# A change to a kernel

A Trainium2 kernel in Tile for eight cores. Each change is traced through the code before it is run; then its result is given, and at the end why.

## The inputs

From the reference program:

~~~python
D_MODEL = 1024
BATCH = 1
SEQ = 2048
DEPTH = 2
N_MIXERS = 2
CONV_K = 4
EPS = 1e-6
M_INNER = 2 * D_MODEL
M_HEADS = 4
M_DV = M_INNER // M_HEADS
M_DK = M_DV // 2
M_CHUNK = 64
R_WIDTH = 3 * D_MODEL // 2
R_BLOCKS = 8
R_BS = R_WIDTH // R_BLOCKS
LRU_C = 8.0
N_A = (DEPTH + 1) // 2
N_B = DEPTH // 2
kernel_name = "hybrid_mlstm_rglru_trunk"
_drawn_inputs = setup_float32
def setup_float32(seed: int = 0) -> dict:
    key = jax.random.key(0)
    ks = iter(jax.random.split(key, 32))
    nrm = lambda shape, scale: jax.random.normal(next(ks), shape, jnp.float32) * scale
    i_w = 3 * M_INNER + 2 * M_HEADS
    lam_u = jax.random.uniform(next(ks), (N_B, R_WIDTH), jnp.float32, 0.9, 0.999)
    sig = lam_u ** (1.0 / LRU_C)
    b_f = jnp.broadcast_to(jnp.linspace(3.0, 6.0, M_HEADS, dtype=jnp.float32), (N_A, M_HEADS))
    return {
        "x": nrm((BATCH, SEQ, D_MODEL), 1.0),
        "ln_g": 1.0 + nrm((DEPTH, D_MODEL), 0.05),
        "final_g": 1.0 + nrm((D_MODEL,), 0.05),
        "m_w_in": nrm((N_A, D_MODEL, i_w), D_MODEL ** -0.5),
        "m_conv_w": nrm((N_A, CONV_K, M_INNER), CONV_K ** -0.5),
        "m_conv_b": nrm((N_A, M_INNER), 0.02),
        "m_w_q": nrm((N_A, M_HEADS, M_DV, M_DK), M_DV ** -0.5),
        "m_w_k": nrm((N_A, M_HEADS, M_DV, M_DK), M_DV ** -0.5),
        "m_w_v": nrm((N_A, M_HEADS, M_DV, M_DV), M_DV ** -0.5),
        "m_b_i": nrm((N_A, M_HEADS), 0.1),
        "m_b_f": b_f + nrm((N_A, M_HEADS), 0.1),
        "m_norm_w": 1.0 + nrm((N_A, M_INNER), 0.05),
        "m_skip": 1.0 + nrm((N_A, M_INNER), 0.05),
        "m_w_out": nrm((N_A, M_INNER, D_MODEL), M_INNER ** -0.5),
        "r_w_in": nrm((N_B, D_MODEL, 2 * R_WIDTH), D_MODEL ** -0.5),
        "r_conv_w": nrm((N_B, CONV_K, R_WIDTH), CONV_K ** -0.5),
        "r_conv_b": nrm((N_B, R_WIDTH), 0.02),
        "r_w_a": nrm((N_B, R_BLOCKS, R_BS, R_BS), R_BS ** -0.5),
        "r_b_a": nrm((N_B, R_WIDTH), 0.02),
        "r_w_x": nrm((N_B, R_BLOCKS, R_BS, R_BS), R_BS ** -0.5),
        "r_b_x": nrm((N_B, R_WIDTH), 0.02),
        "r_lam": jnp.log(sig / (1.0 - sig)),
        "r_w_out": nrm((N_B, R_WIDTH, D_MODEL), R_WIDTH ** -0.5),
    }
def setup_float32(seed=0):
    import zlib
    import numpy as np
    out = dict(_drawn_inputs(seed))
    spreads = {}
    factors = {'m_conv_b': 3.146,
     'm_b_i': 200.0,
     'm_skip': 3.378,
     'r_b_a': 52.608,
     'r_b_x': 23.994,
     'm_norm_w': 3.182}
    for name, (base, spread) in spreads.items():
        noise = np.random.default_rng([zlib.crc32(name.encode()), seed]).standard_normal(out[name].shape)
        drawn = base * np.exp(spread * noise) if base else spread * noise
        out[name] = __import__('jax').numpy.asarray(drawn.astype(out[name].dtype))
    for name, factor in factors.items():
        out[name] = (out[name] * factor).astype(out[name].dtype)
    return out
def setup_inputs():
    return {k: jnp.asarray(v).astype(jnp.bfloat16) for k, v in setup_float32(0).items()}
~~~

## The kernel

This version passes the check below. Parts that the changes do not touch are left out, as marked.

~~~python
import numpy as np
import ml_dtypes
from concourse import mybir
import concourse.bass as bass
from concourse.libnrt import PhysicalAddress, get_dma_mask_from_physical
from concourse.replica_groups import logical_to_physical_core_id
BF = mybir.dt.bfloat16
F32 = mybir.dt.float32
AL = mybir.AluOpType
AF = mybir.ActivationFunctionType
AX = mybir.AxisListType
PSUM = bass.MemoryType.PSUM
GROUPS = [list(range(8))]
EPS = 1e-6
NEG = -1e30
def input_shard_spec():
    return {"x": (None, ("core_a", "core_b", "hbm"), None)}
def kernel(tc, ins, outs):
    nc = tc.nc
    V, S, G, PE, SY = nc.vector, nc.scalar, nc.gpsimd, nc.tensor, nc.sync
    out = outs[0]
    x = ins["x"]
    tblv = np.zeros((8, 128, 137), np.float32)
    for p in range(8):
        tblv[p, :, 0] = 1.0 if p > 0 else 0.0
        tblv[p, :, 1 + p] = 1.0
        tblv[p, p // 2, 9:] = 1.0
# ... lines 28 to 40 left out
    ET = mybir.EngineType
    ORD = {ET.PE, ET.Activation, ET.DVE, ET.Pool}
    ctxs = []
    def pool(name, bufs, space=None):
        p = tc.tile_pool(name=name, bufs=bufs, space=space) if space is not None else tc.tile_pool(name=name, bufs=bufs)
        ctxs.append(p)
        return p.__enter__()
    cp = pool("const", 1)
    wpool = pool("wts", 5)
# ... lines 50 to 54 left out
    def ps(name, cols=512):
        return pmm.tile([128, 512], F32, name=name, tag="mm")
    def xchg(out_ap, in_ap, **kw):
        with tc.collective(replica_groups=GROUPS, shared_outs=[out_ap], sems=1) as cc:
            inc = cc.remote_dma_broadcast_einops(out_ap, in_ap, remote_sem=cc.sems[0], **kw)
            cc.wait_inc(cc.sems[0], inc, acquire=[out_ap])
            return cc.last_trigger
    xt = act.tile([128, 2, 1024], BF, name="xt")
    ident = cp.tile([128, 128], BF, name="ident")
    pr = cp.tile([128, 2, 128], BF, name="pr")
    tbl = cp.tile([128, 137], F32, name="tbl")
    wgt = cp.tile([128, 8, 8], BF, name="wgt")
    wg2 = cp.tile([128, 8, 36], BF, name="wg2")
    bif = cp.tile([4, 2], BF, name="bif")
    cstt = cp.tile([128, 128], F32, name="cstt")
    selt = cp.tile([68, 524], BF, name="selt")
    gbf = cp.tile([128, 1024], BF, name="gbf")
    lg = cp.tile([16, 128], BF, name="lg")
    SY.dma_start(out=xt[:, 0, :], in_=x[0, 0:128, :])
    S.dma_start(out=xt[:, 1, :], in_=x[0, 128:256, :])
    S.dma_start(out=ident[:], in_=id_d[:, :])
    def ploads(eng, col, items):
        r0 = 0
        for a, n in items:
            a = a.rearrange("j (t p) -> (j t) p", p=128) if len(a.shape) == 2 else a.rearrange("(t p) -> t p", p=128)
            eng.dma_start(out=pr[r0:r0 + n, col, :], in_=a)
            r0 += n
    SY.dma_start(out=lg[:], in_=ins["ln_g"].rearrange("j (t p) -> (j t) p", p=128))
# ... lines 83 to 87 left out
    G.dma_start(out=tbl[:], in_=tbl_d[bass.ds(pid, 1), :, :].rearrange("o p f -> p (o f)"))
    def wload(src, shape, nm, split=2, tag=None, eng=None, after=None):
        t = act.tile(shape, BF, name=nm, tag=tag) if tag else wpool.tile(shape, BF, name=nm, tag="w")
        if after is not None:
            V.tensor_copy(t[:, 0::shape[1] // split, 0:1], after.unsqueeze(1).broadcast_to((128, split, 1)))
        n = shape[1] // split
        for i in range(split):
            (eng or SY).dma_start(out=t[:, i * n:(i + 1) * n, :], in_=src[:, i * n:(i + 1) * n, :])
        return t
    win = ins["m_w_in"][0]
    def winchunk(base, j, nm, split=2):
        return wload(win[:, base + j * 512: base + (j + 1) * 512].rearrange("(k p) f -> p k f", p=128), [128, 8, 512], nm, split)
    wo0 = winchunk(4096, 0, "wo", 4)
    wxm = [winchunk(0, 0, "wxm", 4)]
    SY.dma_start(out=selt[:], in_=sel_d[:, :])
    SY.dma_start(out=cstt[:], in_=cst_d[:, :])
    wxm.append(winchunk(0, 1, "wxm", 4))
    wxm.append(winchunk(0, 2, "wxm", 4))
    SY.dma_start(out=gbf[:], in_=ins["final_g"][:].partition_broadcast(128))
    mhalf = cp.tile([128, 4], F32, name="mhalf")
    V.memset(mhalf[:], -0.5)
    ones = cp.tile([128, 4], BF, name="ones")
    V.memset(ones[:], 1.0)
    onesf = cp.tile([4, 256], F32, name="onesf")
    V.memset(onesf[:], 1.0)
    def sumsq(xin, ss, c, n, dve=False):
        if dve:
            V.scalar_tensor_tensor(u1[:, 0, 0:n], xin, 1.0, xin, AL.mult, AL.mult, accum_out=ss[:, c:c + 1])
        else:
            junk = tmp.tile([128, 1024], BF, name="junk", tag="junk", bufs=1)
            S.activation(junk[:, 0:n], xin, AF.Square, accum_out=ss[:, c:c + 1])
    def rfinish(ss, parts):
        if parts == 2:
            V.tensor_tensor(ss[:, 0:1], ss[:, 0:1], ss[:, 3:4], AL.add)
        V.tensor_scalar(ss[:, 1:2], ss[:, 0:1], 1.0 / 1024, EPS, AL.mult, AL.add)
        G.tensor_tensor(ss[:, 2:3], ss[:, 1:2], mhalf[:, 0:1], AL.pow)
        return ss[:, 2:3]
    def transp8(src):
        p = ptr.tile([128, 8, 128], BF, name="ptrt", tag="tr")
        for k in range(8):
            PE.transpose(p[:, k, :], src[:, k * 128:(k + 1) * 128], ident[:])
        return p
    prm = cp.tile([128, 112], F32, name="prm")
    lgT = cp.tile([128, 16], F32, name="lgT")
    def params1():
        p = ptr.tile([128, 8, 128], BF, name="ptrt", tag="tr")
        PE.transpose(p[:, 0, 0:112], pr[0:112, 0, :], ident[0:112, 0:112])
        V.tensor_copy(prm[:], p[:, 0, 0:112])
    p = ptr.tile([128, 8, 128], BF, name="ptrt", tag="tr")
    PE.transpose(p[:, 0, 0:16], lg[:], ident[0:16, 0:16])
    V.tensor_copy(lgT[:], p[:, 0, 0:16])
    def cw(j, t):
        return prm[:, j * 16 + t: 1 + j * 16 + t]
    def gT(l):
        return lgT[:, 8 * l:8 * l + 8].unsqueeze(2).broadcast_to((128, 8, 128))
    uT = act.tile([128, 8, 260], BF, name="uT", tag="U")
    u1 = act.tile([128, 2, 1024], BF, name="u1")
    scs = []
    with tc.manual_schedule(engines={ET.Activation}):
        for t in range(2):
            ss = tmp.tile([128, 4], F32, name="ss", tag="ss", bufs=4)
            sumsq(xt[:, t, :], ss, 0, 1024, dve=t == 0)
            scs.append(rfinish(ss, 1))
        ploads(S, 0, ((ins["m_conv_w"][0], 64), (ins["m_conv_b"][0], 16), (ins["m_norm_w"][0], 16), (ins["m_skip"][0], 16)))
        ploads(S, 1, ((ins["r_conv_w"][0], 48), (ins["r_conv_b"][0], 12), (ins["r_b_a"][0], 12), (ins["r_b_x"][0], 12), (ins["r_lam"][0], 12)))
    for t in range(2):
        V.tensor_scalar(u1[:, t, :], xt[:, t, :], scs[t], None, AL.mult)
        p = transp8(u1[:, t, :])
        for c in range(2):
            ks = slice(4 * c, 4 * c + 4)
            V.tensor_tensor(uT[:, ks, 4 + t * 128: 4 + (t + 1) * 128], p[:, ks, :], gT(0)[:, ks, :], AL.mult)
    h0_s = act.tile([128, 8, 3], BF, name="h0_s")
    h0_r = act.tile([128, 8, 24], BF, name="h0_r")
    V.tensor_copy(h0_s[:], uT[:, :, 257:260])
    xchg(h0_r[:], h0_s[:].rearrange("p a b -> p (a b)"), repeat="R p f -> S p R f")
    o2 = act.tile([128, 2, 2048], BF, name="o2", tag="O")
    oth = {}
    def o_mm(j, w, tt):
        p = ps("po")
        for k in range(8):
            PE.matmul(p[:], lhsT=uT[:, k, 4 + tt * 128: 4 + (tt + 1) * 128], rhs=w[:, k, :], start=k == 0, stop=k == 7)
        return p
    def o_th(j, tt, p):
        th5 = tmp.tile([128, 512], F32, name="th5", tag="th5", bufs=2)
        oth[j, tt] = th5
        S.activation(th5[:], p[:], AF.Tanh, scale=0.5)
    def o_fin(j, tt, p):
        V.tensor_scalar(o2[:, tt, j * 512:(j + 1) * 512], oth[j, tt][:], 1.0, None, AL.add)
    def ochunk(j, w, tts):
        for tt in tts:
            p = ps("po")
            for k in range(8):
                PE.matmul(p[:], lhsT=uT[:, k, 4 + tt * 128: 4 + (tt + 1) * 128], rhs=w[:, k, :], start=k == 0, stop=k == 7)
            th5 = tmp.tile([128, 512], F32, name="th5", tag="th5", bufs=2)
            S.activation(th5[:], p[:], AF.Tanh, scale=0.5)
            V.tensor_scalar(o2[:, tt, j * 512:(j + 1) * 512], th5[:], 1.0, None, AL.add)
    ochunk(0, wo0, [0])
    G.tensor_scalar(uT[:, :, 1:4], h0_r[:, bass.ds((pid + 7) % 8, 1), :].rearrange("p o (a b) -> p (o a) b", a=8), tbl[:, 0:1], None, AL.mult)
    with tc.manual_schedule(engines={ET.Activation, ET.PE}):
        V.tensor_copy(wg2[:, :, 0:4], wgt[:, :, 0:4])
        V.tensor_copy(wg2[:, :, 32:36], wgt[:, :, 4:8])
        pg = psm.tile([128, 512], F32, name="pg", tag="sm")
        for k in range(8):
            PE.matmul(pg[0:36, 0:256], lhsT=wg2[:, k, :], rhs=uT[:, k, 4:260], start=k == 0, stop=k == 7)
        gt = act.tile([4, 10, 260], F32, name="gt", tag="G")
        bff = cp.tile([4, 2], F32, name="bff")
        V.tensor_copy(bff[:], bif[:])
        IR, FP, LF, FC, GG, MM, NM, NMT, WL, EM = (gt[:, i, 0:256] for i in range(10))
        V.tensor_scalar(FP, pg[32:36, 0:256], bff[:, 1:2], None, AL.add)
        S.activation(LF, FP, AF.Abs)
        S.activation(LF, LF, AF.Exp, scale=-1.0)
        S.activation(LF, LF, AF.Ln, bias=1.0)
# ... lines 200 to 204 left out
        sc_s = act.tile([128, 2], F32, name="sc_s")
        sc_r = act.tile([128, 8, 2], F32, name="sc_r")
# ... lines 207 to 211 left out
        prm2 = cp.tile([128, 96], F32, name="prm2")
        p = ptr.tile([128, 8, 128], BF, name="ptrt", tag="tr")
        PE.transpose(p[:, 0, 0:96], pr[0:96, 1, :], ident[0:96, 0:96])
        V.tensor_copy(prm2[:], p[:, 0, 0:96])
        lamt = cp.tile([128, 6, 12], F32, name="lamt")
        hb = cp.tile([128, 24], F32, name="hb")
        V.tensor_scalar(hb[:], prm2[:, 60:84], 0.5, None, AL.mult)
        S.activation(lamt[:, 0, :], prm2[:, 84:96], AF.Abs)
        S.activation(lamt[:, 0, :], lamt[:, 0, :], AF.Exp, scale=-1.0)
    xchg(sc_r[:], sc_s[:], repeat="R p f -> S p R f")
    m_all = act.tile([4, 9], F32, name="m_all")
    V.memset(m_all[:], 0.0)
    sm4 = act.tile([4, 64], F32, name="sm4")
    g3 = act.tile([68, 256], F32, name="g3", tag="PG")
    G.memset(g3[:], 0.0)
    g3b = act.tile([68, 260], BF, name="g3b")
    G.memset(g3b[:], 0.0)
    mid = act.tile([4, 260], BF, name="mid")
    def gsplit():
        hi, r, m = g3b[0:4, 0:257], gt[:, 8, 0:257], mid[:, 0:257]
        V.tensor_copy(hi, gt[:, 6, 0:257])
        V.tensor_tensor(r, gt[:, 6, 0:257], hi, AL.subtract)
        V.tensor_copy(m, r)
        V.tensor_tensor(g3b[64:68, 0:257], r, m, AL.subtract)
        V.tensor_copy(g3b[32:36, 0:257], m)
# ... lines 237 to 250 left out
    def gexps():
        S.activation(sm4[:, 16:24], sm4[:, 8:16], AF.Exp)
        S.activation(g3[32:36, :], GG, AF.Exp, bias=gt[:, 6, 255:256])
        S.activation(g3[64:68, :], NMT, AF.Exp)
    xmb = act.tile([128, 16, 260], BF, name="xmb", tag="A")
    xc = act.tile([128, 16, 256], BF, name="xc", tag="X")
    yc = act.tile([128, 8, 256], F32, name="yc", tag="KK")
    def xmtile(t):
        j, i = t // 4, t % 4
        if j == 3 and i == 0:
            wxm.append(winchunk(0, 3, "wxm"))
        p = ps("pxm")
        for k in range(8):
            PE.matmul(p[:, 0:259], lhsT=wxm[j][:, k, i * 128:(i + 1) * 128], rhs=uT[:, k, 1:260], start=k == 0, stop=k == 7)
        S.activation(xmb[:, t, 1:260], p[:, 0:259], AF.Copy)
        G.tensor_scalar(yc[:, t % 8, :], xmb[:, t, 1:257], cw(0, t), prm[:, 64 + t:65 + t], AL.mult, AL.add)
    def xmtap(t, jj):
        if 0 <= t < 16:
            V.scalar_tensor_tensor(yc[:, t % 8, :], xmb[:, t, 1 + jj:257 + jj], cw(jj, t), yc[:, t % 8, :], AL.mult, AL.add)
    def xmsilu(t):
        S.activation(xc[:, t, :], yc[:, t % 8, :], AF.Silu)
    v = act.tile([128, 2, 2048], BF, name="v", tag="Vv")
    wv = {}
    def vtile(h, tt):
        hp, h2 = h // 2, h % 2
        if hp not in wv:
            wv[hp] = wload(ins["m_w_v"][0, 2 * hp:2 * hp + 2].rearrange("h (k p) f -> p (h k) f", p=128), [128, 8, 512], "wv")
        p = ps("pv")
        for k in range(4):
            PE.matmul(p[:], lhsT=xmb[:, 4 * h + k, 4 + tt * 128: 4 + (tt + 1) * 128], rhs=wv[hp][:, h2 * 4 + k, :], start=k == 0, stop=k == 3)
        S.activation(v[:, tt, h * 512:(h + 1) * 512], p[:], AF.Copy)
    gtk = act.tile([128, 32], F32, name="gtk")
    selp = cp.tile([68, 136], BF, name="selp")
    G.memset(selp[:], 0.0)
    g3r = act.tile([68, 256], F32, name="g3r", tag="CA")
    g3s = act.tile([68, 3, 256], BF, name="g3s", tag="C")
# ... lines 287 to 300 left out
    def ptks():
        ptk = psm.tile([128, 512], F32, name="ptk", tag="sm")
        for st in range(2):
            for b in range(3):
                PE.matmul(ptk[:, st * 12:st * 12 + 12], lhsT=g3s[:, b, st * 128:(st + 1) * 128], rhs=selt[:, 512:524], start=b == 0, stop=b == 2)
        PE.matmul(ptk[:, 24:32], lhsT=selp[:, 0:128], rhs=dsp, start=True, stop=True)
        V.tensor_copy(gtk[:], ptk[:, 0:32])
    def gs(st, h): return gtk[:, st * 12 + h: st * 12 + h + 1]
    def wl(st, h): return gtk[:, st * 12 + 4 + h: st * 12 + 5 + h]
    def em(tt): return gtk[:, tt * 12 + 8: tt * 12 + 12]
    dcol = gtk[:, 24:32]
    diag = act.tile([128, 48, 128], BF, name="diag", tag="DG")
    def dg(c0, c1):
        for c in range(c0, c1):
            G.tensor_scalar(diag[:, c, :], ident[:], prm2[:, c:c + 1], None, AL.mult)
    Wx = act.tile([128, 4096], BF, name="Wx", tag="W")
# ... lines 317 to 319 left out
    minb = act.tile([128, 4], F32, name="minb")
    wxs = {}
    def wexp_mm(h):
        p = psm.tile([128, 512], F32, name="pE", tag="sm")
        PE.matmul(p[:, 0:257], lhsT=selt[:, 128 * h:128 * (h + 1)], rhs=g3b[:, 0:257], start=True, stop=True)
        wxs[h] = p
    def wexp_s(h):
        p = wxs[h]
        V.tensor_copy(minb[:, h:h + 1], p[:, 256:257])
        tw = tmp.tile([128, 256], F32, name="tw", tag="junk", bufs=1)
        for c in range(2):
            V.scalar_tensor_tensor(tw[:, c * 128:(c + 1) * 128], p[:, c * 128:(c + 1) * 128], gs(c, h), cstt[:, 0:128], AL.add, AL.add)
        S.activation(Ab[:, h, :], p[:, 0:256], AF.Exp, bias=minb[:, h:h + 1])
        S.activation(Wt[:, h, 128:256], p[:, 128:256], AF.Exp, bias=gs(0, h))
        S.activation(Wt[:, h, :].rearrange("p (a b) -> p a b", b=128)[:, 0:3:2, :], tw[:].rearrange("p (a b) -> p a b", b=128), AF.Exp)
    with tc.manual_schedule(engines=ORD | {ET.SP}):
        nsil = 0
        def taps(t):
            xmtap(t, 1)
            xmtap(t - 1, 2)
            xmtap(t - 2, 3)
# ... lines 341 to 384 left out
    kk_ = act.tile([128, 2, 2048], BF, name="kk_", tag="KK")
    kT = kk_[:, 0, :].rearrange("p (a b) -> p a b", a=8)
    kw = kk_[:, 1, :].rearrange("p (a b) -> p a b", a=2)
    qq_ = act.tile([128, 2, 2048], BF, name="qq_", tag="QQ")
    qT = qq_[:, 0, :].rearrange("p (a b) -> p a b", a=8)
    qa = qq_[:, 1, :].rearrange("p (a b) -> p a b", a=8)
    cs = act.tile([128, 8, 520], BF, name="cs", tag="B")
    cr = act.tile([128, 8, 520], BF, name="cr", tag="C")
    V.memset(cs[:, :, 512:520], 0.0)
    wk = wload(ins["m_w_k"][0].rearrange("h (k p) f -> p (h k) f", p=128), [128, 16, 256], "wk")
    pn = psm.tile([128, 512], F32, name="pn", tag="sm")
    cse = []
    def kproj(h):
        for e in range(2):
            p = ps("pk")
            for k in range(4):
                PE.matmul(p[:, 0:256], lhsT=wk[:, 4 * h + k, e * 128:(e + 1) * 128], rhs=xc[:, 4 * h + k, :], start=k == 0, stop=k == 3)
            if h == 0:
                V.tensor_copy(kT[:, 2 * h + e, :], p[:, 0:256])
            else:
                S.activation(kT[:, 2 * h + e, :], p[:, 0:256], AF.Copy)
    def ktrans(h):
        p2 = ptr.tile([128, 8, 128], BF, name="ptk2", tag="tr")
        for st in range(2):
            for e in range(2):
                PE.transpose(p2[:, 2 * st + e, :], kT[:, 2 * h + e, st * 128:(st + 1) * 128], ident[:])
        for st in range(2):
            V.tensor_scalar(kw[:, st, h * 256:(h + 1) * 256].rearrange("p (e f) -> p e f", e=2), p2[:, 2 * st:2 * st + 2, :], wl(st, h), None, AL.mult)
    def kstate(h):
        for e in range(2):
# ... lines 415 to 421 left out
            if e == 0:
                V.tensor_copy(cs[:, 2 * h + e, 0:512], p[:])
            else:
                cse.append(S.activation(cs[:, 2 * h + e, 0:512], p[:], AF.Copy))
    kproj(0)
    kproj(1)
# ... lines 428 to 437 left out
    V.tensor_copy(cs[:, :, 512:513], pn[:, 0:8].unsqueeze(2))
    xchg(cr[:], cs[:], rearrange="R P S F -> S P R F")
    with tc.issue_after(cse[3].ins):
        S.activation(lamt[:, 0, :], lamt[:, 0, :], AF.Ln, bias=1.0)
    V.tensor_scalar(lamt[:, 1, :], prm2[:, 84:96], -1.0, 0.0, AL.mult, AL.max)
    V.tensor_tensor(lamt[:, 1, :], lamt[:, 1, :], lamt[:, 0, :], AL.add)
    V.tensor_scalar(lamt[:, 2, :], lamt[:, 1, :], 4.0, None, AL.mult)
    xcs = act.tile([128, 16, 256], BF, name="xcs", tag="XS")
    for t in range(16):
        G.tensor_scalar(xcs[:, t, :], xc[:, t, :], prm[:, 96 + t:97 + t], None, AL.mult)
    wq = wload(ins["m_w_q"][0].rearrange("h (k p) f -> p (h k) f", p=128), [128, 16, 256], "wq")
    for h in range(4):
        for e in range(2):
# ... lines 451 to 453 left out
            if e == 0:
                S.activation(qT[:, 2 * h + e, :], p[:, 0:256], AF.Copy, scale=1.0 / 16)
            else:
                V.tensor_scalar(qT[:, 2 * h + e, :], p[:, 0:256], 1.0 / 16, None, AL.mult)
            V.tensor_tensor(qa[:, 2 * h + e, :], qT[:, 2 * h + e, :], Ab[:, h, :], AL.mult)
# ... lines 459 to 465 left out
    ps_s = act.tile([128, 8, 520], BF, name="ps_s", tag="D")
    Cin = act.tile([128, 8, 520], BF, name="Cin", tag="CA")
    V.memset(ps_s[:, 0, :], 0.0)
    stt = act.tile([128, 2, 520], F32, name="stt")
    V.memset(stt[:, 0, :], 0.0)
    sti = []
    for r in range(7):
        for c in range(2):
            cl = slice(c * 260, c * 260 + 260)
            o_ = stt[:, (r + 1) % 2, cl] if r < 6 else ps_s[:, 7, cl]
            b = V.scalar_tensor_tensor(o_, stt[:, r % 2, cl], dcol[:, r:r + 1], cr[:, r, cl], AL.mult, AL.add)
        sti.append(b)
        if r < 6:
            G.tensor_copy(ps_s[:, r + 1, :], stt[:, (r + 1) % 2, :])
    a2 = xchg(Cin[:], ps_s[:], rearrange="R P S F -> S P R F")
    Az = act.tile([128, 16, 256], BF, name="Az", tag="A")
    Bz = xcs
    szt = act.tile([128, 16, 256], BF, name="szt", tag="KK")
    wz = {}
    def ztile(t):
        j, i = t // 4, t % 4
        if j not in wz:
            wz[j] = winchunk(2048, j, "wz")
        p = ps("pz")
        for k in range(8):
            PE.matmul(p[:, 0:256], lhsT=wz[j][:, k, i * 128:(i + 1) * 128], rhs=uT[:, k, 4:260], start=k == 0, stop=k == 7)
        S.activation(szt[:, t, :], p[:, 0:256], AF.Silu)
        if t < 12:
            zmul(t)
    def zmul(t):
        with tc.issue_after(sti[6].ins):
            V.tensor_scalar(Az[:, t, :], szt[:, t, :], prm[:, 80 + t:81 + t], None, AL.mult)
        with tc.issue_after(a2.ins):
            G.tensor_tensor(Bz[:, t, :], xcs[:, t, :], szt[:, t, :], AL.mult)
    for t in range(12):
        ztile(t)
    wz[3] = winchunk(2048, 3, "wz")
    yT = act.tile([128, 16, 256], BF, name="yT", tag="G")
    x1 = act.tile([128, 2, 1024], F32, name="x1", tag="KK")
    x1b = act.tile([128, 2, 1024], BF, name="x1b")
    u2T = act.tile([128, 8, 256], BF, name="u2T", tag="U")
    hh = act.tile([128, 2, 2048], BF, name="hh", tag="B")
    hn = act.tile([128, 2, 2048], BF, name="hn", tag="D")
    sts = {}
    def num_den(tt):
        sl = slice(tt * 128, (tt + 1) * 128)
        pd = psm.tile([128, 512], F32, name="pd", tag="sm")
        for h in range(4):
            for e in range(2):
                PE.matmul(pd[:, h:h + 1], lhsT=qa[:, 2 * h + e, sl], rhs=Cin[:, 2 * h + e, 512:513], start=e == 0, stop=False)
            PE.matmul(pd[:, h:h + 1], lhsT=SmT[:, h, tt * 128:(tt + 1) * 128], rhs=ones[:, 0:1], start=False, stop=tt == 0)
            if tt == 1:
                PE.matmul(pd[:, h:h + 1], lhsT=SmT[:, h, 256:384], rhs=ones[:, 0:1], start=False, stop=True)
        st4 = tmp.tile([128, 44], F32, name="st4", tag="st4", bufs=2)
        sts[tt] = st4
# ... lines 521 to 524 left out
    def num_sv(tt, h):
        p = psm.tile([128, 512], F32, name="pN", tag="sm") if (tt, h) == (0, 0) else ps("pN")
        pNs[tt, h] = p
        hs_ = slice(h * 512, (h + 1) * 512)
        PE.matmul(p[:], lhsT=SmT[:, h, tt * 128:(tt + 1) * 128], rhs=v[:, 0, hs_], start=True, stop=False)
        if tt == 1:
            PE.matmul(p[:], lhsT=SmT[:, h, 256:384], rhs=v[:, 1, hs_], start=False, stop=False)
    def num_qc(tt, h):
        st4, p = sts[tt], pNs[tt, h]
        sl = slice(tt * 128, (tt + 1) * 128)
        hs_ = slice(h * 512, (h + 1) * 512)
        for e in range(2):
            PE.matmul(p[:], lhsT=qa[:, 2 * h + e, sl], rhs=Cin[:, 2 * h + e, 0:512], start=False, stop=e == 1)
        V.scalar_tensor_tensor(hh[:, tt, hs_], p[:], st4[:, 8 + h:9 + h], o2[:, tt, hs_], AL.mult, AL.mult, accum_out=st4[:, 12 + h:13 + h])
        junk = tmp.tile([128, 1024], BF, name="junk2", tag="junk", bufs=1)
        S.activation(junk[:, 512 * (h % 2):512 * (h % 2) + 512], hh[:, tt, hs_], AF.Square, accum_out=st4[:, 16 + h:17 + h])
    def num_fin(tt, c):
# ... lines 542 to 548 left out
        elif c == 3:
            V.tensor_scalar(st4[:, 32:36], st4[:, 28:32], 0.0, 4 * EPS, AL.max, AL.add)
            G.tensor_tensor(st4[:, 36:40], st4[:, 32:36], mhalf[:], AL.pow)
        else:
            V.scalar_tensor_tensor(st4[:, 40:44], st4[:, 20:24], -1.0, st4[:, 36:40], AL.mult, AL.mult)
    pth = {}
    def gate_hn(tt, h):
        st4 = sts[tt]
        hs_ = slice(h * 512, (h + 1) * 512)
        V.tensor_scalar(hn[:, tt, hs_], hh[:, tt, hs_], st4[:, 36 + h:37 + h], st4[:, 40 + h:41 + h], AL.mult, AL.add)
    def gate_pt(tt, h):
        p2 = ptr.tile([128, 8, 128], BF, name="pth", tag="tr")
        for i in range(4):
            PE.transpose(p2[:, i, :], hn[:, tt, h * 512 + i * 128: h * 512 + (i + 1) * 128], ident[:])
        pth[tt, h] = p2
    def gate_tr(tt, h):
        gate_hn(tt, h)
        gate_pt(tt, h)
    def gate_y(tt, h):
        sl = slice(tt * 128, (tt + 1) * 128)
        V.tensor_tensor(yT[:, 4 * h:4 * h + 4, sl], pth[tt, h][:, 0:4, :], Az[:, 4 * h:4 * h + 4, sl], AL.mult)
    def gate_a(tt, h, eng):
        sl = slice(tt * 128, (tt + 1) * 128)
        eng.tensor_tensor(yT[:, 4 * h:4 * h + 4, sl], yT[:, 4 * h:4 * h + 4, sl], Bz[:, 4 * h:4 * h + 4, sl], AL.add)
    opp, oss = {}, {}
    def op_mm(tt, h):
        if h == 0:
            opp[tt] = [ps("pwo"), ps("pwo")]
            oss[tt] = tmp.tile([128, 4], F32, name="ss", tag="ss", bufs=4)
        for n in range(2):
            p = opp[tt][n]
            ns = slice(n * 512, (n + 1) * 512)
            for k in range(4 * h, 4 * h + 4):
                PE.matmul(p[:], lhsT=yT[:, k, tt * 128:(tt + 1) * 128], rhs=wob[k // 4][:, k % 4, ns], start=k == 0, stop=k == 15)
    def op_fin(tt):
        pp, ss = opp[tt], oss[tt]
        junk = tmp.tile([128, 1024], BF, name="junk", tag="junk", bufs=1)
        for n in range(2):
            ns = slice(n * 512, (n + 1) * 512)
            V.tensor_tensor(x1[:, tt, ns], pp[n][:], xt[:, tt, ns], AL.add)
            S.activation(junk[:, ns], x1[:, tt, ns], AF.Square, accum_out=ss[:, 3 * n:3 * n + 1])
# ... lines 590 to 595 left out
    def op_x1b(tt):
        S.activation(x1b[:, tt, :], x1[:, tt, :], AF.Copy)
    def u2tr(tt):
        p = transp8(u1[:, tt, :])
        for c in range(2):
            ks = slice(4 * c, 4 * c + 4)
            V.tensor_tensor(u2T[:, ks, tt * 128:(tt + 1) * 128], p[:, ks, :], gT(1)[:, ks, :], AL.mult)
    wob = [wload(ins["m_w_out"][0, c * 512:(c + 1) * 512, :].rearrange("(k p) f -> p k f", p=128), [128, 4, 1024], "wout", after=ps_s[:, 7, 0:1] if c in (1, 2) else None) for c in range(4)]
    rwin = ins["r_w_in"][0]
    rwv = rwin.rearrange("(k p) (j f) -> j p k f", p=128, f=512)
    rwov = ins["r_w_out"][0].rearrange("(c k p) f -> c p k f", p=128, k=4)
    rw = [wload(rwv[j], [128, 8, 512], f"rw{j}", tag=(None, "CA", "C")[j], after=ps_s[:, 7, 0:1] if j == 2 else None) for j in range(3)]
    xr = act.tile([128, 12, 260], BF, name="xr", tag="X")
    xc2 = act.tile([128, 12, 256], BF, name="xc2", tag="W")
    aa = act.tile([128, 12, 256], F32, name="aa", tag="G")
    t1 = act.tile([128, 12, 256], BF, name="t1", tag="D")
    igx = act.tile([128, 12, 256], BF, name="igx", tag="A")
    NP = 6
    sth = act.tile([128, 2, 12], F32, name="sth")
    Pth = act.tile([128, 16, 256], BF, name="Pth", tag="XS")
    Pc = Pth[:, 0:NP, :]
    thi = Pth[:, NP:16, :]
    nthi = 16 - NP
    def pscan(t):
        V.tensor_tensor_scan(Pc[:, t, :], aa[:, t, :], aa[:, t, :], 1.0, AL.mult, AL.min)
    def pend(g):
        n = 6 if g == 0 else NP - 6
        V.tensor_copy(ag_s[g][:, 0:n].unsqueeze(2), Pc[:, 6 * g:6 * g + n, 255:256])
    ag_s = [act.tile([128, 12], F32, name=f"ag_s{i}") for i in range(2)]
    ag_r = [act.tile([128, 8, 12], F32, name=f"ag_r{i}") for i in range(2)]
    sg = act.tile([128, 12, 256], BF, name="sg", tag="O")
    pre = act.tile([128, 2, 3, 6, 9], F32, name="pre", tag="PG")
    hin = act.tile([128, 2, 6], F32, name="hin")
    dum = act.tile([128, 1], F32, name="dum")
    rwo = []
    wbd = []
    def build_wbd():
        for gi, nm in enumerate(("r_w_a", "r_w_x")):
            wb = act.tile([128, 4, 3, 384], BF, name=f"wbd{gi}", tag=("QQ", "Vv")[gi])
# ... lines 635 to 642 left out
            S.dma_start(out=wb[:, :, 2, 192:384], in_=src[1, 64:192])
            wbd.append(wb)
    def xrproj(tt, q, pl=None):
        p = psm.tile([128, 512], F32, name="pxr", tag="sm") if pl else ps("pxr")
        for i in range(3):
            t = 3 * q + i
            for k in range(8):
                PE.matmul(p[:, i * 128:(i + 1) * 128], lhsT=rw[t // 4][:, k, (t % 4) * 128:(t % 4 + 1) * 128], rhs=u2T[:, k, tt * 128:(tt + 1) * 128], start=k == 0, stop=k == 7)
        dst = xr[:, 3 * q:3 * q + 3, 4 + tt * 128: 4 + (tt + 1) * 128]
        src = p[:, 0:384].rearrange("p (i f) -> p i f", i=3)
        if tt == 1:
            S.activation(dst, src, AF.Copy)
        else:
            V.tensor_copy(dst, src)
    def halo(g):
        hs_s = act.tile([128, 6, 3], BF, name=f"hs_s{g}")
        hs_r = act.tile([128, 8, 18], BF, name=f"hs_r{g}")
        gs_ = slice(6 * g, 6 * g + 6)
        G.tensor_copy(hs_s[:], xr[:, gs_, 257:260])
        xchg(hs_r[:], hs_s[:].rearrange("p a b -> p (a b)"), repeat="R p f -> S p R f")
        G.tensor_scalar(xr[:, gs_, 1:4], hs_r[:, bass.ds((pid + 7) % 8, 1), :].rearrange("p o (a b) -> p (o a) b", a=6), tbl[:, 0:1], None, AL.mult)
    def xr0(t):
        p = ps("pxr") if t < 4 else psm.tile([128, 512], F32, name="pxr", tag="sm")
        for k in range(8):
            PE.matmul(p[:, 0:128], lhsT=rw[t // 4][:, k, (t % 4) * 128:(t % 4 + 1) * 128], rhs=u2T[:, k, 0:128], start=k == 0, stop=k == 7)
        V.tensor_copy(xr[:, t, 4:132], p[:, 0:128])
    def conv(t):
        p = ps("pcv")
        for jj in range(4):
            PE.matmul(p[:, 0:256], lhsT=diag[:, jj * 12 + t, :], rhs=xr[:, t, 1 + jj:257 + jj], start=jj == 0, stop=jj == 3)
        V.tensor_scalar(xc2[:, t, :], p[:, 0:256], prm2[:, 48 + t:49 + t], None, AL.add)
    def gate(t):
        q, mt = t // 3, t % 3
        kts = ((0, 1), (0, 1, 2), (1, 2))[mt]
        p = ps("pga")
        for gi in range(2):
            for kt in kts:
                PE.matmul(p[:, gi * 256:(gi + 1) * 256], lhsT=wbd[gi][:, q, kt, mt * 128:(mt + 1) * 128], rhs=xc2[:, 3 * q + kt, :], start=kt == kts[0], stop=kt == kts[-1])
        thr = tmp.tile([128, 256], F32, name="thr", tag="th", bufs=3)
        S.activation(thr[:], p[:, 0:256], AF.Tanh, scale=0.5, bias=hb[:, t:t + 1], accum_out=sth[:, 0, t:t + 1] if t >= NP else None)
        S.activation(thi[:, t % nthi, :], p[:, 256:512], AF.Tanh, scale=0.5, bias=hb[:, 12 + t:13 + t])
        G.tensor_scalar(aa[:, t, :], thr[:], 1.0, lamt[:, 2, t:t + 1], AL.add, AL.mult)
    def sths(_):
        V.scalar_tensor_tensor(sth[:, 1, NP:12], sth[:, 0, NP:12], 256.0, lamt[:, 2, NP:12], AL.add, AL.mult)
    def ig(t):
        V.scalar_tensor_tensor(igx[:, t, :], thi[:, t % nthi, :], 1.0, xc2[:, t, :], AL.add, AL.mult)
    def expsq(q):
        qss = (slice(3 * q, 3 * q + 2), slice(3 * q + 2, 3 * q + 3))
        for qs in qss:
            S.activation(t1[:, qs, :], aa[:, qs, :], AF.Tanh, scale=0.5)
        for qs in qss:
            S.activation(aa[:, qs, :], aa[:, qs, :], AF.Exp, scale=-1.0)
    def igxq(q):
        for t in range(3 * q, 3 * q + 3):
            V.scalar_tensor_tensor(igx[:, t, :], aa[:, t, :], 1.0, igx[:, t, :], AL.add, AL.mult)
    def bmul(t, eng):
        eng.tensor_tensor(igx[:, t, :], igx[:, t, :], t1[:, t, :], AL.mult)
    def scan1(t):
        V.tensor_tensor_scan(h1[:, t, :], aa[:, t, :], igx[:, t, :], 0.0, AL.mult, AL.add)
    def hend(g):
        V.tensor_copy(ag_s[g][:, 6:12].unsqueeze(2), h1[:, 6 * g:6 * g + 6, 255:256])
    def carry(g):
        V.tensor_copy(pre[:, g, 0:2, :, 1:9], ag_r[g][:].rearrange("p r (a c) -> p a c r", a=2))
        f = lambda i: pre[:, g, i].rearrange("p a b -> p (a b)")
        V.tensor_tensor_scan(f(2), f(0), f(1), 0.0, AL.mult, AL.add)
        G.tensor_copy(hin[:, g, :].unsqueeze(2), pre[:, g, 2, :, bass.ds(pid, 1)])
    gp = {}
    def gproj(c):
        pl, tg = ((psm, "sm"), (psm, "sm"), (ptr, "tr"), (ptr, "tr"), (pmm, "mm"), (pmm, "mm"))[c]
        p = pl.tile([128, 512], F32, name="pg2", tag=tg)
        gp[c] = p
        for i in range(2):
            t = 2 * c + i
            for k in range(8):
                PE.matmul(p[:, i * 256:(i + 1) * 256], lhsT=rw[3 + t // 4][:, k, (t % 4) * 128:(t % 4 + 1) * 128], rhs=u2T[:, k, :], start=k == 0, stop=k == 7)
    def gsilu(c):
        S.activation(sg[:, 2 * c:2 * c + 2, :], gp[c][:].rearrange("p (a b) -> p a b", a=2), AF.Silu)
    V.memset(dum[:], 1.0)
    with tc.manual_schedule(engines=ORD):
        for h in range(4):
            num_sv(1, h)
        num_den(1)
        for h in range(4):
            num_qc(1, h)
        num_sv(0, 0)
        num_den(0)
        num_fin(1, 0)
        num_qc(0, 0)
        num_fin(1, 1)
        num_sv(0, 1)
        num_fin(1, 2)
        num_fin(1, 3)
        num_qc(0, 1)
        num_sv(0, 2)
        num_qc(0, 2)
        num_sv(0, 3)
        num_fin(1, 4)
        gate_hn(1, 0)
        num_qc(0, 3)
        ztile(12)
        ztile(13)
        gate_pt(1, 0)
        ztile(14)
        gate_tr(1, 1)
        ztile(15)
        gate_y(1, 0)
        num_fin(0, 0)
        gate_tr(1, 2)
        num_fin(0, 1)
        gate_a(1, 0, V)
        num_fin(0, 2)
        gate_y(1, 1)
        num_fin(0, 3)
        op_mm(1, 0)
        zmul(12)
        zmul(13)
        gate_a(1, 1, V)
        zmul(14)
        zmul(15)
        gate_y(1, 2)
        gate_tr(1, 3)
        op_mm(1, 1)
        gate_a(1, 2, V)
        num_fin(0, 4)
        gate_y(1, 3)
        gate_tr(0, 0)
        gate_a(1, 3, V)
        op_mm(1, 2)
        gate_tr(0, 1)
        gate_y(0, 0)
        gate_a(0, 0, G)
        op_mm(1, 3)
        gate_tr(0, 2)
        gate_y(0, 1)
        gate_a(0, 1, G)
        gate_tr(0, 3)
        op_mm(0, 0)
        gate_y(0, 2)
        gate_a(0, 2, V)
        gate_y(0, 3)
        gate_a(0, 3, V)
        op_mm(0, 1)
        op_fin(1)
        op_x1b(1)
        build_wbd()
        G.memset(pre[:], 0.0)
        op_mm(0, 2)
        u2tr(1)
        S.activation(dum[:], dum[:], AF.Exp)
        op_mm(0, 3)
        op_fin(0)
        xrproj(1, 0)
        xrproj(1, 1)
        halo(0)
        xrproj(1, 2, psm)
        u2tr(0)
        xrproj(1, 3, psm)
        op_x1b(0)
        halo(1)
        lastx = xr[:, 11, 259:260]
        xr0(0)
        xr0(1)
        xr0(2)
        xr0(3)
        rw += [wload(rwv[j], [128, 8, 512], f"rw{j}", after=lastx) for j in range(3, 6)]
        rwo.append(wload(rwov[0], [128, 4, 1024], "rwo", after=lastx))
        conv(0)
        conv(1)
        conv(2)
        xr0(4)
        gate(0)
        gate(1)
        gate(2)
        xr0(5)
        xr0(6)
        conv(3)
        conv(4)
        conv(5)
        expsq(0)
        ig(0)
        ig(1)
        ig(2)
        xr0(7)
        pscan(0)
        pscan(1)
        gate(3)
        gate(4)
        gate(5)
        xr0(8)
        conv(6)
        conv(7)
        conv(8)
        pscan(2)
        xr0(9)
        expsq(1)
        ig(3)
        ig(4)
        ig(5)
        pscan(3)
        pscan(4)
        gate(6)
        gate(7)
        gate(8)
        xr0(10)
        xr0(11)
        conv(9)
        conv(10)
        conv(11)
        expsq(2)
        ig(6)
        ig(7)
        ig(8)
        pscan(5)
        gate(9)
        gate(10)
        gate(11)
        igxq(0)
        ig(9)
        ig(10)
        ig(11)
        sths(0)
        igxq(1)
        gproj(0)
        pend(0)
        expsq(3)
        S.activation(ag_s[1][:, NP - 6:6], sth[:, 1, NP:12], AF.Exp, scale=-1.0)
        igxq(2)
        for t in (11,):
            V.scalar_tensor_tensor(igx[:, t, :], aa[:, t, :], 1.0, igx[:, t, :], AL.add, AL.mult)
        for t in (9, 10):
            G.tensor_tensor(thi[:, t % nthi, :], aa[:, t, :], igx[:, t, :], AL.mult)
            G.tensor_tensor(igx[:, t, :], igx[:, t, :], thi[:, t % nthi, :], AL.add)
        for sl_ in (slice(0, 1), slice(1, 3), slice(3, 6), slice(6, 9), slice(9, 12)):
            S.activation(t1[:, sl_, :], t1[:, sl_, :], AF.Sqrt, scale=0.25)
        for c in range(1, 6):
            gproj(c)
        h1 = act.tile([128, 12, 256], BF, name="h1", tag="CA")
        for t in range(12):
            bmul(t, V if t < 2 else G)
        for t in range(12):
            scan1(t)
            if t == 5:
                hend(0)
                xchg(ag_r[0][:], ag_s[0][:], repeat="R p f -> S p R f")
            if t == 10:
                carry(0)
        for c in range(6):
            gsilu(c)
        S.activation(dum[:], dum[:], AF.Sqrt)
        hend(1)
        xchg(ag_r[1][:], ag_s[1][:], repeat="R p f -> S p R f")
    for c in range(1, 3):
        rwo.append(wload(rwov[c], [128, 4, 1024], "rwo"))
    y2 = act.tile([128, 12, 256], BF, name="y2", tag="B")
    fo = act.tile([128, 2, 1024], BF, name="fo", tag="U")
    outv = out[0].rearrange("(r t p) f -> p t r f", p=128, t=2)
    frt = [[act.tile([128, 2, 7, 256], BF, name=f"fr{tt}{n}", tag=("X", "W", "QQ", "Vv")[2 * tt + n]) for n in range(2)] for tt in range(2)]
    frs = [[frt[tt][c // 2][:, c % 2] for c in range(4)] for tt in range(2)]
    flat = [f for fr in frs for f in fr]
    pgt = act.tile([128, 1024], F32, name="pgt", tag="C")
    with tc.collective(replica_groups=GROUPS, shared_outs=flat, sems=8, alternate_barrier_sems=True) as cc:
        def hfull(tt, t):
            sl = slice(tt * 128, (tt + 1) * 128)
            if t >= NP:
                V.tensor_tensor_scan(h1[:, t, sl], aa[:, t, sl], igx[:, t, sl], hin[:, t // 6, t % 6:t % 6 + 1] if tt == 0 else h1[:, t, 127:128], AL.mult, AL.add)
                return
            V.scalar_tensor_tensor(h1[:, t, sl], Pc[:, t, sl], hin[:, t // 6, t % 6:t % 6 + 1], h1[:, t, sl], AL.mult, AL.add)
        def y2m(tt, t, eng=V):
            sl = slice(tt * 128, (tt + 1) * 128)
            eng.tensor_tensor(y2[:, t, sl], h1[:, t, sl], sg[:, t, sl], AL.mult)
        fss, fpp = {}, {}
        def fres(tt):
            pp = [ps("pwo2"), ps("pwo2")]
            ss = tmp.tile([128, 4], F32, name="ss", tag="ss", bufs=4)
            fss[tt], fpp[tt] = ss, pp
            for n in range(2):
                PE.matmul(pp[n][:], lhsT=ident[:], rhs=x1b[:, tt, n * 512:(n + 1) * 512], start=True, stop=False)
        def fproj(tt):
            ss, pp = fss[tt], fpp[tt]
            for ks in [(k,) for k in range(9)] + [(9, 10, 11)]:
                for n in range(2):
                    for k in ks:
                        PE.matmul(pp[n][:], lhsT=y2[:, k, tt * 128:(tt + 1) * 128], rhs=rwo[k // 4][:, k % 4, n * 512:(n + 1) * 512], start=False, stop=k == 11)
            junk = tmp.tile([128, 1024], BF, name="junk", tag="junk", bufs=1)
            S.activation(junk[:, 0:512], pp[0][:], AF.Square, accum_out=ss[:, 0:1])
            S.activation(junk[:, 512:1024], pp[1][:], AF.Square, accum_out=ss[:, 1:2])
        def fnorm(tt):
            ss, pp = fss[tt], fpp[tt]
            V.tensor_scalar(ss[:, 2:3], ss[:, 0:1], 1.0 / 1024, EPS, AL.mult, AL.add)
            if tt == 1:
                V.tensor_tensor(pgt[:, 0:512], pp[0][:], gbf[:, 0:512], AL.mult)
            S.activation(ss[:, 3:4], ss[:, 1:2], AF.Sqrt, scale=1.0 / 1024, bias=ss[:, 2:3])
        def fout(tt):
            ss, pp = fss[tt], fpp[tt]
            V.reciprocal(ss[:, 0:1], ss[:, 3:4])
            for c in range(4):
                n, cs_ = c // 2, slice(c * 256, (c + 1) * 256)
                if tt == 0 or c >= 2:
                    V.scalar_tensor_tensor(fo[:, tt, cs_], pp[n][:, (c % 2) * 256:(c % 2) * 256 + 256], ss[:, 0:1], gbf[:, cs_], AL.mult, AL.mult)
                else:
                    S.activation(fo[:, tt, cs_], pgt[:, cs_], AF.Copy, scale=ss[:, 0:1])
        with tc.manual_schedule(engines=ORD):
            fres(0)
            fres(1)
            for t in range(6):
                if t == 4:
                    carry(1)
                hfull(0, t)
                if t > 0:
                    y2m(0, t - 1)
            y2m(0, 5)
            for t in range(6, 12):
                hfull(0, t)
                if t > 6:
                    y2m(0, t - 1, G if t - 1 in (7, 9) else V)
            hfull(1, 0)
            y2m(0, 11)
            fproj(0)
            for t in range(6):
                if t > 0:
                    hfull(1, t)
                y2m(1, t, G)
            fnorm(0)
            hfull(1, 6)
            hfull(1, 7)
            y2m(1, 6)
            fout(0)
            hfull(1, 8)
            y2m(1, 7)
            for t in range(9, 12):
                hfull(1, t)
                y2m(1, t - 1)
            y2m(1, 11)
            fproj(1)
            fnorm(1)
            fout(1)
        for arm in tc.SwitchCoreId([ET.Pool, ET.SP]):
            rank = arm.logical % 8
            if rank == 0:
                cc.wait_entry_barrier(synchronizes=flat)
                tot = 0
                for r in range(1, 8):
                    src = logical_to_physical_core_id(arm.logical + r, arm.node_id_4)
                    tot += bin(get_dma_mask_from_physical(src, arm.pa.phys)).count("1")
                for c in range(8):
                    cc.wait_inc(cc.sems[c], tot, acquire=[flat[c]])
                for tt in range(2):
                    for c in range(2 - tt):
                        w = 512 * (1 + tt)
                        SY.dma_start(out=outv[:, tt, 0, c * w:(c + 1) * w], in_=fo[:, tt, c * w:(c + 1) * w])
                    for c in range(4):
                        SY.dma_start(out=outv[:, tt, 1:8, c * 256:(c + 1) * 256], in_=frs[tt][c])
            else:
                dst = PhysicalAddress.from_phys(logical_to_physical_core_id(arm.logical - rank, arm.node_id_4), node_id=arm.node_id_4)
                for tt in range(2):
                    for c in range(4):
                        cc.remote_dma(frs[tt][c][:, rank - 1, :], fo[:, tt, c * 256:(c + 1) * 256], remote_sem=cc.sems[4 * tt + c], pid=dst.pnc, routing_id=dst.rid,
                                      dma_engine_mask=get_dma_mask_from_physical(arm.pa.phys, dst.phys))
    for c in reversed(ctxs):
        c.__exit__(None, None, None)
~~~

## The check

Each version is built for the chip and then run in the instruction-level simulator with its race detector on. The run must end, and the outputs must be finite and agree with the reference within bounds. A version can fail by a data race, a semaphore race, a deadlock, NaN or inf, wrong values, a read of memory that it has not written, or a refusal by the build. The simulator fills memory that was never written with NaN and refuses most reads of bytes that still belong to an earlier tile. Tile gives a tile its slot at its first write; tiles of one tag take their slots in the order in which the code first writes them, while other ready work may be reordered; a deadlock over slots is found when the kernel is built.

## Change 1, to the kernel above

~~~diff
--- before.py
+++ after.py
@@ -877,6 +877,16 @@
         for c in range(1, 6):
             gproj(c)
         h1 = act.tile([128, 12, 256], BF, name="h1", tag="CA")
+        y2 = act.tile([128, 12, 256], BF, name="y2", tag="B")
+        def hfull(tt, t):
+            sl = slice(tt * 128, (tt + 1) * 128)
+            if t >= NP:
+                V.tensor_tensor_scan(h1[:, t, sl], aa[:, t, sl], igx[:, t, sl], hin[:, t // 6, t % 6:t % 6 + 1] if tt == 0 else h1[:, t, 127:128], AL.mult, AL.add)
+                return
+            V.scalar_tensor_tensor(h1[:, t, sl], Pc[:, t, sl], hin[:, t // 6, t % 6:t % 6 + 1], h1[:, t, sl], AL.mult, AL.add)
+        def y2m(tt, t, eng=V):
+            sl = slice(tt * 128, (tt + 1) * 128)
+            eng.tensor_tensor(y2[:, t, sl], h1[:, t, sl], sg[:, t, sl], AL.mult)
         for t in range(12):
             bmul(t, V if t < 2 else G)
         for t in range(12):
@@ -886,6 +896,10 @@
                 xchg(ag_r[0][:], ag_s[0][:], repeat="R p f -> S p R f")
             if t == 10:
                 carry(0)
+                hfull(0, 0)
+                hfull(0, 1)
+                y2m(0, 0)
+                y2m(0, 1)
         for c in range(6):
             gsilu(c)
         S.activation(dum[:], dum[:], AF.Sqrt)
@@ -893,7 +907,6 @@
         xchg(ag_r[1][:], ag_s[1][:], repeat="R p f -> S p R f")
     for c in range(1, 3):
         rwo.append(wload(rwov[c], [128, 4, 1024], "rwo"))
-    y2 = act.tile([128, 12, 256], BF, name="y2", tag="B")
     fo = act.tile([128, 2, 1024], BF, name="fo", tag="U")
     outv = out[0].rearrange("(r t p) f -> p t r f", p=128, t=2)
     frt = [[act.tile([128, 2, 7, 256], BF, name=f"fr{tt}{n}", tag=("X", "W", "QQ", "Vv")[2 * tt + n]) for n in range(2)] for tt in range(2)]
@@ -901,15 +914,6 @@
     flat = [f for fr in frs for f in fr]
     pgt = act.tile([128, 1024], F32, name="pgt", tag="C")
     with tc.collective(replica_groups=GROUPS, shared_outs=flat, sems=8, alternate_barrier_sems=True) as cc:
-        def hfull(tt, t):
-            sl = slice(tt * 128, (tt + 1) * 128)
-            if t >= NP:
-                V.tensor_tensor_scan(h1[:, t, sl], aa[:, t, sl], igx[:, t, sl], hin[:, t // 6, t % 6:t % 6 + 1] if tt == 0 else h1[:, t, 127:128], AL.mult, AL.add)
-                return
-            V.scalar_tensor_tensor(h1[:, t, sl], Pc[:, t, sl], hin[:, t // 6, t % 6:t % 6 + 1], h1[:, t, sl], AL.mult, AL.add)
-        def y2m(tt, t, eng=V):
-            sl = slice(tt * 128, (tt + 1) * 128)
-            eng.tensor_tensor(y2[:, t, sl], h1[:, t, sl], sg[:, t, sl], AL.mult)
         fss, fpp = {}, {}
         def fres(tt):
             pp = [ps("pwo2"), ps("pwo2")]
@@ -944,11 +948,11 @@
         with tc.manual_schedule(engines=ORD):
             fres(0)
             fres(1)
-            for t in range(6):
-                if t == 4:
+            for t in range(2, 6):
+                if t == 5:
                     carry(1)
                 hfull(0, t)
-                if t > 0:
+                if t > 2:
                     y2m(0, t - 1)
             y2m(0, 5)
             for t in range(6, 12):
~~~

### Trace

1. The diff, hunk by hunk.
 - Hunk 1 moves `y2 = act.tile([128, 12, 256], BF, name="y2", tag="B")`, `hfull` and `y2m` up, next to the `h1` tile (tag CA). It touches tag B and names only.
 - Hunk 2 adds `hfull(0, 0)`, `hfull(0, 1)`, `y2m(0, 0)`, `y2m(0, 1)` after `carry(0)` at `t == 10`. They touch h1, Pc, hin, sg and y2, all on the Vector engine.
 - Hunks 3 and 4 delete the old y2 tile and the old definitions inside the collective block.
 - Hunk 5 changes the first loop to `range(2, 6)`, moves `carry(1)` from t=4 to t=5, and starts y2m at `t > 2`.

2. Tag B. Its tiles are `cs`, then `hh`, then `y2`. The last readers of hh are the `gate_hn` calls, the latest being (0,3) through `gate_tr(0, 3)`, far above. The first write of y2 now comes at t=10 of the scan loop, still after hh in code order. The shape is unchanged, so no space moves. This closes.

3. Do `hfull(0, 0)` and `hfull(0, 1)` find their operands? For t=0 the branch is `V.scalar_tensor_tensor(h1[:, 0, 0:128], Pc[:, 0, 0:128], hin[:, 0, 0:1], h1[:, 0, 0:128], ...)`. Pc[:,0] comes from `pscan(0)` and h1[:,0] from `scan1(0)`, both earlier. hin[:, 0, :] is written by the G copy in `carry(0)`, which stands just before. That copy and its inputs `pre` and `ag_r[0]` are tracked tiles, so semaphores order them.

4. Does the in-place write to h1[:, 0, 0:128] spoil a later reader? `hend(0)` read column 255 at t=5, before, and the write covers only columns 0 to 127. `hfull(1, 0)` uses columns 128 to 255 with Pc and hin. `scan1(11)` touches only h1[:, 11]. No harm arises.

5. `y2m(0, 0)` is `V.tensor_tensor(y2[:, 0, 0:128], h1[:, 0, 0:128], sg[:, 0, 0:128], AL.mult)`. Who has written sg by then? `sg = act.tile([128, 12, 256], BF, name="sg", tag="O")` only declares it. Its only printed writer is `gsilu`: `S.activation(sg[:, 2 * c:2 * c + 2, :], gp[c][:]..., AF.Silu)`. The printed calls are `for c in range(6): gsilu(c)`, placed after the whole `for t in range(12)` loop.
 By hand: at t=10 come scan1(10), carry(0), hfull(0,0), hfull(0,1), y2m(0,0), y2m(0,1); at t=11 scan1(11); only then gsilu(0), which would write sg[:, 0:2].

6. Could a reordering put gsilu(0) first? Dependencies follow the traced order of accesses. The y2m read is traced before the gsilu write, so the edge is write-after-read: gsilu waits for y2m, never the reverse. `tc.manual_schedule(engines=ORD)` also covers DVE and Activation. `gproj` runs earlier but fills only PSUM banks, not sg.

7. What do the bytes hold? Tag O belonged to `o2`, written in `ochunk` and the left-out schedule, and last read in `num_qc` as `o2[:, tt, hs_]`. A tile gets its slot at its first write, and sg has had none at y2m(0,0). The read therefore names a tile with no written contents: either unwritten memory or the bytes of o2. Even with an address it would multiply h1 by 1 + tanh values rather than by silu of the gate projection. No left-out range lies between the sg declaration and this read except the part of build_wbd, which prints only wbd work.

8. The remaining places, briefly. `carry(1)` at t=5 precedes `hfull(0, 5)`, which uses hin[:, 0], and the t≥6 calls using hin[:, 1]; that order holds. The pairs are t=3→y2m 2, t=4→3, t=5→4, then `y2m(0, 5)`; with tiles 0 and 1 done early, all twelve are covered once. In the second half `hfull(1, 0)` precedes the `y2m(1, t, G)` loop. `fproj(0)` reads all of y2 columns 0 to 127 after `y2m(0, 11)`. The deleted closures have no waits of their own.

9. Could it appear first as a stall? A read with no writer has no semaphore to wait on, so nothing need block; a builder refusal of a read from a slotless tile is possible, but no printed line shows such a check.

10. Weighing: the one certain fault is `y2m(0, 0)` reading sg ahead of `gsilu(0)`, on every schedule. NaN or wrong values would only follow after it. The forecast is a read of memory that was never written or still holds another tile's data.

Verdict before the run: it reads memory that it has not written, or goes out of bounds (chance of passing: 3 in 100).

### Result

The version read memory that it had not written, or went out of bounds.

~~~text
concourse.bass_interp.WorkerFailure: Worker process crashed during simulation: 1 (exit code 1), 2 (exit code 1), 4 (exit code 1), 5 (exit code 1), 6 (exit code 1), 7 (exit code 1), 8 (exit code 1)
Worker 1 raised RuntimeError: Attempt to read data for sbuf tensor sg_1291 (id: 115) accessed memory that's potentially conflicting with
- o2_226 (line 163, id: 33)
(The other workers' errors are in this exception's `raised`, and on stderr.)
~~~

## Trying a fix

Step 5 found it: `y2m(0, 0)` reads `sg` before any `gsilu`. The message's `sg_1291` is that tile; `o2_226` is the earlier tenant of tag O from step 7. Both `y2m` calls must follow `gsilu(0)`; after the second exchange they also cannot hold back `hend(1)`.

~~~diff
--- before.py
+++ after.py
@@ -899,6 +899,4 @@
                 hfull(0, 0)
                 hfull(0, 1)
-                y2m(0, 0)
-                y2m(0, 1)
         for c in range(6):
             gsilu(c)
@@ -906,4 +904,6 @@
         hend(1)
         xchg(ag_r[1][:], ag_s[1][:], repeat="R p f -> S p R f")
+        y2m(0, 0)
+        y2m(0, 1)
     for c in range(1, 3):
         rwo.append(wload(rwov[c], [128, 4, 1024], "rwo"))
~~~

`gsilu(0)` writes `sg[:, 0:2]` before both moved reads, so each read gains a producer to wait for. The early `hfull` calls stay and need only `scan1`, `pscan` and `carry(0)`. All twelve tiles are still multiplied once, and no space total changes. The remaining risk is a cycle through the earlier first write of `y2` in tag B, or a fault the crash hid; `hh` is long finished by then, so this weighs little. Chance of passing: 91 in 100.

The patched version passed the check.

The run confirms that order was the fault and that `y2` may take its slot where the patch first writes it, after the second exchange; the patched version was not run on a chip. The patch cures the fault. It gives up the place of the two `y2m` calls inside the scan loop, while both early `hfull` calls stay. Putting `gsilu(0)` before the loop would be another place, since `gproj(0)` stands earlier still; no run tested it.

## Why change 1 failed

The rule comes from the check's own statement: a tile takes its slot at its first write, and most reads of bytes still owned by an earlier tile are refused. Outside a run-time loop, a read traced first can only hold back the later write, never be fed by it. Before the change every `y2m` stood in the collective block, after the six `gsilu` calls.

A chip would be harmed too: `y2` tiles 0 and 1, first 128 columns, would hold products with old bytes, and `fproj(0)` would use them. Not run.

The trace in hindsight. The cause reached is the real one, and step 5 decided it; steps 6 and 7 hold as well, on the direction of the dependency and on the earlier tenant of the tag. The result settles step 9's doubt: the build raised no refusal, and the run stopped at the read. The accounts of `hh` in step 2 and of `o2` in step 7 rest partly on left-out lines; the message bears out `o2` only. No second fault was named, and the patched version showed none.

To carry over. When a consumer is moved earlier in a hand-ordered schedule, find the write of each operand it reads, here `sg` as well as `h1`, `Pc` and `hin`, and confirm that it comes first; a tile whose first write is later holds nothing of its own yet, only an earlier tile's bytes or memory never written.
